# A change to a kernel

A Trainium2 kernel in Tile. Each change is traced through the code before it is run; then its result is given, and at the end why.

## The inputs

From the reference program:

~~~python
D_MODEL = 1024
BATCH = 1
SEQ = 1024
DEPTH = 1
CHUNK = 64
BAND_CHUNKS = 9
ATTN_HEADS = 8
HEAD_DIM = 64
ATTN_WIDTH = ATTN_HEADS * HEAD_DIM
POOL_WINDOWS = (2, 4, 8, 16)
POOL_GROUPS = len(POOL_WINDOWS)
POOL_WIDTH = D_MODEL // 2
POOL_GROUP_DIM = POOL_WIDTH // POOL_GROUPS
MAX_REL_DIST = 256
N_REL = 2 * MAX_REL_DIST + 1
D_FF = 2816
CONV_WIDTH = 3
N_BRANCH = 2
IN_WIDTH = 3 * ATTN_WIDTH + POOL_WIDTH + N_BRANCH * D_MODEL
EPS = 1e-6
kernel_name = "hybrid_chunk_attn_pool_sandwich"
_drawn_inputs = setup_inputs
def setup_inputs(seed: int = 0) -> dict:
    key = jax.random.key(seed)
    ks = jax.random.split(key, 20)
    f32 = jnp.float32
    def nrm(k, shape, s):
        return jax.random.normal(k, shape, f32) * s
    return {
        "x": jax.random.normal(ks[0], (BATCH, SEQ, D_MODEL), f32),
        "norm_mix_pre": 1.0 + nrm(ks[1], (DEPTH, D_MODEL), 0.05),
        "w_in": nrm(ks[2], (DEPTH, D_MODEL, IN_WIDTH), D_MODEL ** -0.5),
        "b_gate": nrm(ks[3], (DEPTH, N_BRANCH * D_MODEL), 0.01),
        "rel_bias": nrm(ks[4], (DEPTH, ATTN_HEADS, N_REL), 0.1),
        "w_attn_out": nrm(ks[5], (DEPTH, ATTN_WIDTH, D_MODEL), ATTN_WIDTH ** -0.5),
        "w_pool_group": nrm(ks[6], (DEPTH, POOL_GROUPS, POOL_GROUP_DIM, POOL_GROUP_DIM), POOL_GROUP_DIM ** -0.5),
        "pool_scale": 1.0 + nrm(ks[7], (DEPTH, POOL_WIDTH), 0.1),
        "w_pool_out": nrm(ks[8], (DEPTH, POOL_WIDTH, D_MODEL), POOL_WIDTH ** -0.5),
        "w_o": nrm(ks[9], (DEPTH, D_MODEL, D_MODEL), D_MODEL ** -0.5),
        "norm_mix_post": 1.0 + nrm(ks[10], (DEPTH, D_MODEL), 0.05),
        "norm_ffn_pre": 1.0 + nrm(ks[11], (DEPTH, D_MODEL), 0.05),
        "w_up": nrm(ks[12], (DEPTH, D_MODEL, 2 * D_FF), D_MODEL ** -0.5),
        "conv_w": nrm(ks[13], (DEPTH, CONV_WIDTH, 2 * D_FF), CONV_WIDTH ** -0.5),
        "conv_b": nrm(ks[14], (DEPTH, 2 * D_FF), 0.01),
        "w_down": nrm(ks[15], (DEPTH, D_FF, D_MODEL), D_FF ** -0.5),
        "norm_ffn_post": 1.0 + nrm(ks[16], (DEPTH, D_MODEL), 0.05),
    }
def setup_inputs(seed=0):
    import zlib
    import numpy as np
    out = dict(_drawn_inputs(seed))
    spreads = {}
    factors = {'b_gate': 8.0, 'rel_bias': 6.42, 'conv_b': 7.049}
    for name, (base, spread) in spreads.items():
        noise = np.random.default_rng([zlib.crc32(name.encode()), seed]).standard_normal(out[name].shape)
        drawn = base * np.exp(spread * noise) if base else spread * noise
        out[name] = __import__('jax').numpy.asarray(drawn.astype(out[name].dtype))
    for name, factor in factors.items():
        out[name] = (out[name] * factor).astype(out[name].dtype)
    return out
~~~

## The kernel

This version passes the check below. Parts that the changes do not touch are left out, as marked.

~~~python
from contextlib import ExitStack
import numpy as np
import concourse.bass as bass
import concourse.tile as tile
from concourse import mybir
from concourse._compat import with_exitstack
from concourse.masks import make_identity
F32 = mybir.dt.float32
F32R = mybir.dt.float32r
AF = mybir.ActivationFunctionType
ALU = mybir.AluOpType
PSUM = bass.MemoryType.PSUM
DRAM = bass.MemoryType.DRAM
P = 128
S = 1024
D = 1024
H = 8
DH = 64
# ... lines 19 to 21 left out
EPS = 1e-6
C_BGATE = 0
C_PSCALE = 16
C_CB = 20
C_CW = 64
C_INV = 196
C_GAIN = 212
NCOL = 220
IN_PAIRS = (
    [(16 + m, 24 + m) for m in range(4)]
    + [(12, 13), (14, 15)]
    + [(8, 9), (10, 11)]
    + [(16 + m, 24 + m) for m in range(4, 8)]
# ... lines 35 to 41 stand in the diff
        if kw.get("space") is not DRAM:
            kw["reuse_waits"] = "tile"
        return st.enter_context(tc.tile_pool(name=name, bufs=bufs, **kw))
    const = pool(ctx, "const", 1)
    rawp = pool(ctx, "rawp", 6)
    wsp = pool(ctx, "wsp", 4)
    dram = ctx.enter_context(tc.tile_pool(name="dram", bufs=1, space=DRAM))
    q_d = dram.tile([4, 2, P, S], F32, name="q_d")
    k_d = dram.tile([4, 2, P, S], F32, name="k_d")
    v_d = dram.tile([4, 2, P, 1024], F32, name="v_d")
    u_d = dram.tile([4, P, S], F32, name="u_d")
    sig_d = dram.tile([16, P, S], F32, name="sig_d")
    tb_d = dram.tile([8, P, S], F32, name="tb_d")
    x1_d = dram.tile([8, P, D], F32, name="x1_d")
    g_d = dram.tile([NG, P, S], F32, name="g_d")
    cv = const.tile([P, NCOL], F32, name="cv")
    ident = const.tile([P, P], F32, name="ident")
    def raw_tile(name):
        return rawp.tile([P, 2048], F32, tag="raw", name=name)
    def split(hi, lo, src, eng=None):
        A.copy(hi, src)
        (eng or V).tensor_tensor(lo, src, hi.bitcast(F32), ALU.subtract)
    def mm3(ps, wh, wl, xh, xl, start, stop):
        n = len(wh)
        for i in range(n):
            for p, (a, b) in enumerate(((wh, xh), (wh, xl), (wl, xh))):
                nc.tensor.matmul(
                    ps, a[i], b[i],
                    start=start and i == 0 and p == 0,
                    stop=stop and i == n - 1 and p == 2,
                    skip_group_check=True,
                )
    def split_w(src, name, eng=None, place=None):
        if place is not None:
            wt = place()
            wh, wl = wt[:, 0], wt[:, 1]
        else:
            wh = wsp.tile([P, 4, P], F32R, tag="wh", name=f"wh_{name}")
            wl = wsp.tile([P, 4, P], F32R, tag="wl", name=f"wl_{name}")
        split(wh, wl, src, eng)
        return wh, wl
    def half_product(raw, X, psp, name, t, tag, evict, ns=1, ws=None, place=None, eng=None):
        w = raw.rearrange("p (f q k c) -> p f q k c", f=2, q=2, k=4)
        acc = [psp.tile([P, 512], F32, tag=tag, name=f"{name}_{f}{t}") for f in range(2)]
        ws = {} if ws is None else ws
        for n in range(ns):
            c = slice(n * 512 // ns, (n + 1) * 512 // ns)
            for i in range(2):
                for f in range(2):
                    if (f, i) not in ws:
                        ws[f, i] = split_w(w[:, f, i], f"{name}_{t}{i}{f}", eng, place)
                    wh, wl = ws[f, i]
                    th, tl = X[i, t]
                    mm3(acc[f][:, c], [wh[:, k] for k in range(4)], [wl[:, k] for k in range(4)],
                        [th[:, k, c] for k in range(4)], [tl[:, k, c] for k in range(4)], i == 0, i == 1)
        for f in range(2):
            evict(f, t, acc[f], None)
    def operands(tp, q, X=None):
        X = X or {}
        T = {f"B{i + 1}{j + 1}": x for (i, j), x in X.items()}
        def sp(name, src, tag=None, cols=False):
            tag = tag or name
            hi = tp.tile([P, 4, 512], F32R, tag=f"{tag}h", name=f"{name}h")
            lo = tp.tile([P, 4, 512], F32R, tag=f"{tag}l", name=f"{name}l")
            for c in range(2):
                s = (slice(None), slice(None), slice(256 * c, 256 * c + 256)) if cols else (
                    slice(None), slice(2 * c, 2 * c + 2))
                split(hi[s], lo[s], src[s], G if name in () else None)
            T[name] = (hi, lo)
            return hi, lo
        def sub(o, a, b, eng):
            for c in range(2):
                s = slice(2 * c, 2 * c + 2)
                eng.tensor_tensor(o[:, s], a[:, s], b[:, s], ALU.subtract)
# ... lines 116 to 129 left out
    class Pair:
        def __init__(self, raw, T, psp, tmp, name, evict, np_=6, eng=G):
            self.early, self.eng = False, eng
# ... lines 133 to 139 left out
        def st(self, n):
            return self.tmp.tile([P, 4, P], F32, tag="S", name=f"{n}_{self.name}", bufs=4)
        def pt(self, n):
            return self.tmp.tile([P, 512], F32, tag="pp", name=f"{n}_{self.name}", bufs=self.np_)
        def bank(self, n):
            return self.psp.tile([P, 512], F32, tag=n, name=f"{n}_{self.name}")
        def prod(self, ps, wsrc, tn, start, n):
            wh, wl = split_w(wsrc, f"{n}_{self.name}")
            th, tl = self.T[tn]
            mm3(ps, [wh[:, i] for i in range(4)], [wl[:, i] for i in range(4)],
                [th[:, i] for i in range(4)], [tl[:, i] for i in range(4)], start, True)
        def first(self):
# ... lines 152 to 171 left out
        def p12(self, w, c1):
            self.early, self.c1 = True, c1
            w = w.rearrange("p (q k c) -> p q k c", q=2, k=4)
            Z = self.bank("m")
            self.prod(Z, w[:, 0], "B11", True, "1")
            A.copy(c1, Z)
            Z = self.bank("m")
            self.prod(Z, w[:, 1], "B21", True, "2")
            self.evict(0, 0, Z, c1)
        def p2(self):
            Z = self.bank("Z")
            self.prod(Z, self.w12, "B21", True, "2")
            self.evict(0, 0, Z, self.c1)
        def p6(self):
            self.u2 = self.pt("u2")
            if self.early:
                self.X = self.bank("X")
# ... lines 189 to 191 left out
            else:
                A.copy(self.u2, self.X)
        def p3(self):
            self.prod(self.Y, self.s4, "B22", False, "3")
            self.evict(0, 1, self.Y, self.u2)
        def p7(self, last):
            self.prod(self.X, self.s3, "T3", False, "7")
            if last:
                self.c7 = self.pt("p7")
                A.copy(self.c7, self.X)
            self.evict(1, 1, self.X, self.c5)
        def p4(self, last):
            X, c = (self.bank("Z"), self.c7) if last else (self.X, self.c1 if self.early else None)
            self.prod(X, self.w22, "T4", last, "4")
            self.evict(1, 0, X, c)
    def run_pair(pair, after, hooks=(), begun=False):
# ... lines 208 to 215 left out
        if after is not None:
            after.first()
# ... lines 218 to 228 left out
    def rstd_of(r, ssq, tmp, n, off=eps):
        v = tmp.tile([P, n], F32, tag="rs_v", name="rs_v")
        s = tmp.tile([P, n], F32, tag="rs_s", name="rs_s")
        a = tmp.tile([P, n], F32, tag="rs_a", name="rs_a")
        V.tensor_scalar(v, ssq, 1.0 / D, off, ALU.mult, ALU.add)
        A.activation(s, ssq, AF.Sqrt, scale=1.0 / D, bias=off)
        V.reciprocal(r, s)
        if n == 1:
            V.scalar_tensor_tensor(a, r, r, v, ALU.mult, ALU.mult)
        else:
            V.tensor_tensor(a, r, r, ALU.mult)
            V.tensor_tensor(a, a, v, ALU.mult)
        V.tensor_scalar(a, a, -0.5, 1.5, ALU.mult, ALU.add)
        V.tensor_tensor(r, r, a, ALU.mult)
    def transpose_to(q, src, t, ps_tile, ev="AA"):
        js = slice((t % 4) * P, (t % 4) * P + P)
        for i in range(2):
            ps = ps_tile()
            for b in range(4):
                c = (4 * i + b) * P
                nc.tensor.transpose(ps[:, b * P:(b + 1) * P], src[:, c:c + P], ident)
            (A.copy if ev[i] == "A" else V.tensor_copy)(
                q[i, t // 4][:, :, js], ps.rearrange("p (k n) -> p k n", k=4))
    mx = [[], []]
    with ExitStack() as ph:
        Tp = pool(ph, "Tp1", 1)
        tmp = pool(ph, "tmp1", 2)
        psp = pool(ph, "ps1", 2, space=PSUM)
        raws = {}
        def load_win(pi):
            raws[pi] = raw_tile(f"win{pi}")
            nc.sync.dma_start(raws[pi], w_in[pi])
        def half_tile(name):
            return tmp.tile([P, 512], F32, tag="pp", bufs=6, name=name)
        def out_tile(f, dt=F32):
            return tmp.tile([P, 512], dt, tag="hl", bufs=4, name=f)
        def two(tag, name):
            return [Tp.tile([P, 4, 512], F32R, tag=tag + x, name=name + x) for x in "hl"]
        XR = {(0, 0): two("T1", "XR00")}
        xts = []
        for n, tag in enumerate(("B11h", "B11l", "B21h", "B21l")):
            x2 = Tp.tile([P, 2, D], F32, tag=tag, name=f"x{n}")
            xts += [x2[:, 0], x2[:, 1]]
        XR[1, 0] = two("T2", "XR10")
        sq = Tp.tile([P, D], F32, tag="B22h", name="sq")
# ... lines 274 to 293 stand in the diff
            nc.sync.dma_start(xts[n], xn[n])
        warm = const.tile([P, 1], F32, name="warm")
        G.memset(warm, 1.0)
        A.activation(warm, warm, AF.Sqrt)
# ... lines 298 to 341 stand in the diff
                V.scalar_tensor_tensor(x, x, gain(i, k), Rb[j], ALU.mult, ALU.mult)
        def evict_first(pi, t):
# ... lines 344 to 350 stand in the diff
        T = {}
        def operand(name, src):
            hi, lo = T[name] = two(name, name)
            for c in range(2):
                s = slice(2 * c, 2 * c + 2)
                split(hi[:, s], lo[:, s], src[:, s])
        def sub(o, a, b):
# ... lines 358 to 372 stand in the diff
                s = slice(512 * t, 512 * t + 512)
                if 8 <= b < 12:
                    if b not in vds:
                        vds[b] = tmp.tile([P, S], F32, tag="o", bufs=4, name=f"vd{b}")
                    d = vds[b][:, s]
                else:
                    d = half_tile(f"d{b}_{t}")
                if add is not None:
                    V.tensor_tensor(d, ps, add, ALU.add)
                elif b < 16:
# ... lines 383 to 391 stand in the diff
                    nc.sync.dma_start(u_d[b - 12][:, s], d)
                else:
                    c = C_BGATE + b - 16
                    A.activation(d, ps if add is None else d, AF.Sigmoid, bias=cv[:, c:c + 1])
                    A.dma_start(sig_d[b - 16][:, s], d)
            return evict
        def values(b):
            for t in range(2):
                pv = psp.tile([P, 512], F32, tag="m", name="vps")
                for i in range(4):
                    c = 512 * t + i * P
                    nc.tensor.transpose(pv[:, i * P:(i + 1) * P], vds[b][:, c:c + P], ident)
                pv = pv.rearrange("p (k h d) -> p k h d", k=4, h=2)
                vt = tmp.tile([P, 4, 2, 2, DH], F32R, tag="o", bufs=4, name="vt")
                split(vt[:, :, :, 0, :], vt[:, :, :, 1, :], pv)
                nc.sync.dma_start(v_d[b - 8, t], vt.bitcast(F32).rearrange("p k h a d -> p (k h a d)"))
        def pooled_load(m):
            u = tmp.tile([P, S], F32, tag="o", name=f"u{m}", bufs=4)
            nc.sync.dma_start(u, u_d[m])
            return u
        def pooled_path(m, u):
            w = POOL_WINDOWS[m]
            src = u
            step = 1
            while step < w:
                dst = tmp.tile([P, S], F32, tag="o", bufs=4, name=f"pl{m}_{step}")
                V.tensor_copy(dst[:, :step], src[:, :step])
                V.tensor_tensor(dst[:, step:], src[:, step:], src[:, :S - step], ALU.add)
                src = dst
                step *= 2
            e = w - 1
            V.tensor_tensor(src[:, :e], src[:, :e], cv[:, C_INV:C_INV + e], ALU.mult)
            V.tensor_tensor(src[:, :e], src[:, :e], u[:, :e], ALU.subtract)
            V.scalar_tensor_tensor(src[:, e:], src[:, e:], 1.0 / w, u[:, e:], ALU.mult, ALU.subtract)
            hi = tmp.tile([P, S], F32R, tag="o", bufs=4, name=f"pdh{m}")
            lo = tmp.tile([P, S], F32R, tag="o", bufs=4, name=f"pdl{m}")
            split(hi, lo, src)
            return hi, lo
        def pooled_out(m, hi, lo):
            wg = tmp.tile([P, P], F32, tag="S", bufs=4, name=f"wg{m}")
            nc.sync.dma_start(wg, w_pg[m])
            wgh = out_tile(f"wgh{m}", F32R)[:, :P]
            wgl = out_tile(f"wgl{m}", F32R)[:, :P]
            split(wgh, wgl, wg)
            for j in range(2):
                s = slice(512 * j, 512 * j + 512)
                ps = psp.tile([P, 512], F32, tag="m", name=f"mxp{m}")
                mm3(ps, [wgh], [wgl], [hi[:, s]], [lo[:, s]], True, True)
                mo = half_tile(f"mo{m}")
                A.activation(mo, ps, AF.Identity, scale=cv[:, C_PSCALE + m:C_PSCALE + m + 1])
                split(*(mx[x][m // 2][:, m % 2, s] for x in range(2)), mo)
        def pair_in(n, eng=G):
            p = Pair(raws.get(n), T, psp, tmp, f"i{n}", evict_in(IN_PAIRS[n]), 6, eng or G)
            return p
        vds, pd = {}, None
        for pi, fb in enumerate(IN_PAIRS):
            for n in (pi + 1, pi + 2):
                if n < len(IN_PAIRS) and n not in raws and pi >= 1 and (pi < 8 or n == pi + 1):
                    load_win(n)
            if pi in (9, 11):
                for x in range(2):
# ... lines 453 to 491 stand in the diff
                for n in (4, 5):
                    w = tmp.tile([P, 1024], F32, tag="o", bufs=4, name=f"w12_{n}")
                    nc.sync.dma_start(w, w_in[n][:, :1024])
                    c = out_tile(f"c1_{n}")
                    wh.append((w, c))
# ... lines 497 to 503 stand in the diff
                nxt.p2()
                operand("T1", q[0, 0])
                early = []
                for n in range(2):
                    p = pair_in(4 + n, None)
                    p.p12(*wh[n])
                    early.append(p)
                    if n == 0:
                        pair.first()
                        sub(q[0, 0], q[1, 1], q[0, 0])
                        operand("T2", q[0, 0])
                pair.sums()
# ... lines 516 to 518 left out
            elif pi == 2:
                nxt.first()
                pair.p6()
                operand("T3", q[0, 1])
                pair.p3()
                sub(q[1, 0], q[1, 0], q[0, 0])
                nxt.sums()
                pair.p7(False)
                operand("T4", q[1, 0])
                nxt.p5()
                pair.p4(False)
                pair = nxt
            else:
                after = early[pi - 3] if 3 <= pi < 5 else pair_in(pi + 1) if pi + 1 < len(IN_PAIRS) else None
                if after is not None and after.early:
# ... lines 534 to 539 stand in the diff
            if pd is not None:
                pooled_out(pi - 9, *pd)
            pd = pooled_path(pi - 8, u) if u is not None else None
    atp = ExitStack()
    ap_ = pool(atp, "atp", 1, side="right")
    ath = ap_.tile([P, 4, S], F32R, name="ath")
    atl = ap_.tile([P, 4, S], F32R, name="atl")
    wrp = pool(atp, "wrp", 2, side="right")
    def load_block(wsrc, m, name):
        wr = wrp.tile([P, 4, P], F32, tag="wr", name=f"wr_{name}{m}")
        nc.sync.dma_start(wr, wsrc[m])
        return wr
    def out_block(wr, m, xh, xl, ps_tile, name, eng=None):
        wh, wl = split_w(wr, f"{name}{m}", eng)
        r = []
        for j in range(2):
            s = slice(512 * j, 512 * j + 512)
            ps = ps_tile(s)
            mm3(ps, [wh[:, i] for i in range(4)], [wl[:, i] for i in range(4)],
                [xh[:, i, s] for i in range(4)], [xl[:, i, s] for i in range(4)], True, True)
            r.append((s, ps))
        return r
    yas = {}
    def load_ya(m):
        st = wrp.tile([P, 2, S], F32, tag="ya", name=f"ya{m}", bufs=3)
        nc.sync.dma_start(st[:, 0], sig_d[m])
        nc.sync.dma_start(st[:, 1], tb_d[m])
# ... lines 567 to 576 stand in the diff
                              v_d[m].rearrange("t p n -> p t n"))
            vvs[m] = vv
        def load_head(h):
# ... lines 580 to 587 stand in the diff
                o = slice(64 * i, 64 * i + 64)
                nc.sync.dma_start(qs[o].bitcast(F32), q_d[m, i][r])
                nc.sync.dma_start(kh[o].bitcast(F32), k_d[m, 0][r])
                nc.sync.dma_start(kl[o].bitcast(F32), k_d[m, 1][r])
            bt = atn.tile([P, 640], F32, tag="bt", name=f"bt{h}")
            nc.sync.dma_start(bt, bias[h])
            e = G if h else V
            e.memset(bt[0:64, 576:640], -1e30)
# ... lines 596 to 603 stand in the diff
            qs, kh, kl, bt = heads[h]
            pes = []
            for a in range(2):
                j = 2 * J + a
                n = min(P * (j + 1), 640)
                k0 = max(0, P * j - 512)
                pst = psS.tile([P, 1024], F32, tag="s", name="pst")
                if n == 640:
                    for c in range(2):
                        for x, kk in enumerate((kh, kl)):
                            nc.tensor.matmul(
                                pst[:, 512 * c:512 * c + 320], qs[:, j * P:(j + 1) * P],
                                kk[:, k0 + 320 * c:k0 + 320 * c + 320],
# ... lines 617 to 619 left out
                else:
                    nn = max(n, 256)
                    for x, kk in enumerate((kh, kl)):
                        nc.tensor.matmul(pst[:, :nn], qs[:, j * P:(j + 1) * P], kk[:, :nn],
# ... lines 624 to 626 left out
                sm = atn.tile([P, 640], F32, tag="sm", name="sm", bufs=3)
                so = sm.rearrange("p (c n) -> p c n", c=2) if n == 640 else sm[:, :n]
                st = atn.tile([P, 4], F32, tag="st", name="st", bufs=6)
                V.tensor_tensor_reduce(so, sv, bv, -1.0, 3e38, ALU.add, ALU.min, st[:, 0:1])
                pe = atn.tile([P, 640], F32, tag="pe", name="pe", bufs=6)
                A.activation(pe[:, :n], sm[:, :n], AF.Exp, scale=-1.0, bias=st[:, 0:1],
                             accum_out=st[:, 1:2])
                V.reciprocal(st[:, 2:3], st[:, 1:2])
                G.tensor_scalar(pe[:, :n], pe[:, :n], st[:, 2:3], 1.0, ALU.mult, ALU.mult)
                pes.append((pe, n // P))
            return pes
        def transposed(J, pes):
# ... lines 639 to 648 left out
            for runs in banks:
                tp = psT.tile([P, 512], F32, tag="t", name="tp")
                c = 0
                for pe, b0, n, s0, a in runs:
                    for b in range(b0, b0 + n):
                        nc.tensor.transpose(tp[:, c * P:(c + 1) * P], pe[:, b * P:(b + 1) * P], ident)
# ... lines 655 to 662 left out
                for c, n, (hi, lo) in moves:
                    split(hi, lo, tp[:, c * P:(c + n) * P].rearrange("p (b q) -> p b q", b=n))
        avs = {}
        def values_of(h, J):
            m, e = h // 2, h % 2
            vv = vvs[m]
# ... lines 669 to 673 left out
            for s in slots:
                kb = 2 * J - 4 + s
                for x, t in enumerate(PT[J % 2]):
# ... lines 677 to 681 left out
            r = slice(64 * e, 64 * e + 64)
            o = slice(64 - 64 * e, 128 - 64 * e)
            sm2 = atn.tile([P, 512], F32, tag="sm2", name="sm2")
            A.copy(sm2[r], f[o])
            V.tensor_tensor(sm2[r], f[r], sm2[r], ALU.add)
            qsl = slice(256 * J - 256, 256 * J + 256)
            split(ath[r, m, qsl], atl[r, m, qsl], sm2[r], G)
        def yb_units():
            for m in range(8):
                sg, wr = ybs[m]
                wh, wl = split_w(wr, f"yb{m}", G if m else V)
                for j in range(2):
                    s = slice(512 * j, 512 * j + 512)
                    ps = psf.tile([P, 512], F32, tag="yb", name="ybp")
                    for i in (0, 2):
                        mm3(ps, [wh[:, k] for k in (i, i + 1)], [wl[:, k] for k in (i, i + 1)],
# ... lines 698 to 700 left out
                        if i == 2:
                            V.tensor_tensor(sg[:, s], ps, sg[:, s], ALU.mult)
                            if j:
                                nc.sync.dma_start(tb_d[m], sg)
                                if m < 6:
                                    load_yb(m + 2)
                        yield
        load_head(0)
        load_yb(0)
        load_pair(0)
        load_head(1)
        load_yb(1)
        PT = []
        for i in range(2):
            pth = atn.tile([P, 6, 256], F32R, name=f"pth{i}", bufs=1)
            ptl = atn.tile([P, 6, 256], F32R, name=f"ptl{i}", bufs=1)
            for t in (pth, ptl):
                G.memset(t[:, 0, 128:256].bitcast(F32), 0.0)
# ... lines 719 to 725 stand in the diff
            if i < len(steps):
                h, J = steps[i]
                if J == 0 and 0 < h < 7:
                    load_head(h + 1)
                    if h % 2:
                        load_pair(h // 2 + 1)
                pend[i] = scores(h, J)
            if 1 <= i <= len(steps):
                transposed(steps[i - 1][1], pend.pop(i - 1))
            for _ in range(NU[i]):
                next(units, None)
            if i >= 2:
                values_of(*steps[i - 2])
        load_ya(0)
        load_ya(1)
        for _ in units:
# ... lines 742 to 746 left out
    mix = [[[(mp if j else home).tile([P, 4, 512], F32R, tag=f"m{i + 1}{x}", name=f"mix{j}{i}{x}")
             for i in range(2)] for x in "hl"] for j in range(2)]
    wopa = pool(mixp, "wopa", 4)
    wo = []
    def load_wo(k2):
        raw = raw_tile(f"wo{k2}")
        nc.sync.dma_start(raw.rearrange("p (k n) -> p k n", k=2),
                          w_o[2 * k2:2 * k2 + 2].rearrange("k p n -> p k n"))
        return raw
    def split_wo(raw, wop, eng=None):
        for k in range(2):
            hi = wop.tile([P, D], F32R, tag="woh", name="woh")
            lo = wop.tile([P, D], F32R, tag="wol", name="wol")
            split(hi, lo, raw[:, k * D:(k + 1) * D], eng)
            wo.append((hi, lo))
    with ExitStack() as ph:
        psy = pool(ph, "psy", 2, space=PSUM)
        wraw = []
        for m in range(8):
# ... lines 766 to 769 left out
            sg, tb, wr = yas[m]
            y = psy.tile([P, S], F32, tag="y", name="y")
            out_block(wr, m, ath, atl, lambda s: y[:, s], "ya", G)
            for s in (slice(0, S),) if m < 7 else (slice(0, 512), slice(512, S)):
                V.tensor_tensor(sg[:, s], y[:, s], sg[:, s], ALU.mult)
                V.tensor_tensor(tb[:, s], sg[:, s], tb[:, s], ALU.add)
# ... lines 776 to 786 left out
    def load_wup(g):
        raws[g] = raw_tile(f"wup{g}")
        nc.sync.dma_start(raws[g], w_up[g])
    q = {(i, j): raw_tile(f"h2_{i}{j}").rearrange("p (k n) -> p k n", k=4)
         for i, j in ((0, 0), (1, 0), (0, 1), (1, 1))}
    psu = pool(upp, "psu", 2, space=PSUM, side="right")
    acc0 = []
    with ExitStack() as ph:
        tmp = pool(ph, "tmp4", 2, side="right")
        psw = pool(ph, "psw", 2, space=PSUM)
        pst4 = pool(ph, "pst4", 2, space=PSUM)
        gp = tmp.tile([P, D], F32, name="gp", bufs=1)
        gf = tmp.tile([P, D], F32, name="gf", bufs=1)
        nc.sync.dma_start(gp, gains[1:2].to_broadcast([P, D]))
        nc.sync.dma_start(gf, gains[2:3].to_broadcast([P, D]))
        xts = {}
        def load_x(t):
            xts[t] = tmp.tile([P, D], F32, tag="xt", name=f"xt{t}", bufs=3)
            nc.sync.dma_start(xts[t], xn[t])
        pss = []
        def norms(t, xt, ps):
            st = tmp.tile([P, 4], F32, tag="st4", name=f"st{t}")
            x1 = tmp.tile([P, D], F32, tag="x1", name=f"x1_{t}", bufs=1)
            tg = tmp.tile([P, D], F32, tag="tg", name=f"tg{t}", bufs=1)
            A.activation(x1, ps, AF.Square, accum_out=st[:, 0:1])
            V.tensor_tensor(tg, ps, gp, ALU.mult)
            rstd_of(st[:, 1:2], st[:, 0:1], tmp, 1)
            V.scalar_tensor_tensor(x1, tg, st[:, 1:2], xt, ALU.mult, ALU.add)
# ... lines 815 to 821 left out
        X = {}
        def first(i):
            hi = home.tile([P, 4, 512], F32R, tag=f"m{i + 1}h", name=f"B{i + 1}1h")
            lo = home.tile([P, 4, 512], F32R, tag=f"m{i + 1}l", name=f"B{i + 1}1l")
# ... lines 826 to 832 left out
        for t in range(8):
            if 0 < t < 7:
                load_x(t + 1)
            xt = xts[t]
            ps = psw.tile([P, D], F32, tag="wo", name=f"wops{t}")
# ... lines 838 to 858 left out
    KH = NG // 2
    CH = (range(0, 4), range(4, 8), range(8, KH))
    blk = {}
    def load_chunk(name, c, place=None):
# ... lines 863 to 869 left out
        if name[0] == "a":
            src = g_d[KH * j + ks[0]:KH * j + ks[0] + n, :, 512 * i:512 * i + 512]
        else:
            src = w_dn[KH * i + ks[0]:KH * i + ks[0] + n, :, 512 * j:512 * j + 512]
        nc.sync.dma_start(t, src.rearrange("k p n -> p k n"))
        blk.setdefault(name, []).extend(t[:, k] for k in range(n))
    def split_a(src, n):
        hi, lo = split_w(src.rearrange("p (k c) -> p k c", k=4), n)
        return hi.rearrange("p k c -> p (k c)"), lo.rearrange("p k c -> p (k c)")
    with ExitStack() as ph:
        Tp = pool(ph, "Tp5", 1)
        tmp = pool(ph, "tmp5", 2)
        psp = pool(ph, "ps5", 2, space=PSUM)
        X, quadrant, rest = operands(Tp, q, X)
# ... lines 884 to 898 left out
        def conv(g, f):
# ... lines 900 to 902 left out
            A.activation(c, hu, AF.Identity, scale=cv[:, C_CW + 88 + b:C_CW + 89 + b],
                         bias=cv[:, C_CB + b:C_CB + b + 1])
# ... lines 905 to 914 left out
        for g in range(NG):
# ... lines 916 to 923 left out
            if g == 0:
# ... lines 925 to 928 left out
                ws = {}
# ... lines 930 to 934 left out
                T = rest()
# ... lines 936 to 957 left out
    with ExitStack() as ph:
# ... lines 959 to 961 left out
        def place(shape, dt, tag, name=None):
# ... lines 963 to 974 left out
        X = [psd.tile([P, 512], F32, name=f"X{t}") for t in range(4)]
        Y = [psd.tile([P, 512], F32, name=f"Y{t}") for t in range(4)]
        def split_b(src, n):
            hi = ring.tile([P, 512], F32R, tag="bh", name=f"bh_{n}")
            lo = ring.tile([P, 512], F32R, tag="bl", name=f"bl_{n}")
# ... lines 980 to 985 left out
        def prod(ps, a, b, n, start, sums=(), ks=range(KH)):
            for k in ks:
                for eng, o, x, y, op in sums:
                    eng.tensor_tensor(o[k], x[k], y[k], op)
                oa, ob = split_a(a[k], f"{n}a{k}"), split_b(b[k], f"{n}b{k}")
                for t in range(4):
                    prod_t(ps, t, [oa], [ob], start and k == 0, k == KH - 1)
        SUB, ADD = ALU.subtract, ALU.add
        with tc.high_priority():
# ... lines 995 to 999 left out
        for t in range(4):
            A.copy(p1[:, t], X[t])
        prod(Y, a12, b21, "p2", True)
        for t in range(4):
            V.tensor_tensor(p1[:, t], Y[t], p1[:, t], ADD)
        prod(Y, a11, b12, "p7", True, ((V, b12, b22, b12, SUB), (V, a11, a11, a21, SUB)))
        for t in range(4):
            A.copy(p7[:, t], Y[t])
        prod(X, a11, b12, "p6", False, ((V, b12, b11, b12, ADD), (V, a11, a22, a11, SUB)))
        u2 = raw_tile("u2").rearrange("p (t n) -> p t n", t=4)
        for t in range(4):
            A.copy(u2[:, t], X[t])
        gp = raw_tile("gp6")
        sq = gp[:, D:D + 512]
        gp = gp[:, :D]
        nc.sync.dma_start(gp, gains[3:4].to_broadcast([P, D]))
        prod(Y, a22, b21, "p4", False, ((V, b21, b21, b12, SUB), (V, a12, a12, a11, SUB)))
        for t in range(4):
            V.tensor_tensor(u2[:, t], Y[t], u2[:, t], ADD)
# ... lines 1019 to 1022 left out
        for t in (4, 6, 0, 2):
            x1 = raw_tile(f"x1_{t}").rearrange("p (t n) -> p t n", t=2)
# ... lines 1025 to 1027 left out
        lt = [place([P, 4, 512], F32R, tag, f"last_{tag}") for tag in ("a22_0", "a22_1", "b21_0", "b21_1")]
        lt = [[x[:, i] for i in range(4)] for x in lt]
        for i, tag in enumerate(("a22_2", "b21_2")):
            x = place([P, 3, 512], F32R, tag, f"last_{tag}")
# ... lines 1032 to 1039 left out
        h = (slice(0, 512), slice(512, 1024))
        def stat(tt, c, src):
            if tt not in st:
                st[tt] = ring.tile([P, 4], F32, tag="st6", name=f"st6_{tt}", bufs=8)
            A.activation(sq, src, AF.Square, accum_out=st[tt][:, c:c + 1])
            if c == 0:
                V.tensor_scalar(st[tt][:, 2:3], st[tt][:, 0:1], 1.0 / D, EPS, ALU.mult, ALU.add)
        def finish(tt, o):
            s = st[tt]
            rstd_of(s[:, 3:4], s[:, 1:2], ring, 1, s[:, 2:3])
            for c in range(2):
                V.scalar_tensor_tensor(o[c], o[c], s[:, 3:4], x1s[tt][:, h[c]], ALU.mult, ALU.add)
                nc.sync.dma_start(out[tt][:, h[c]], o[c])
        for t in range(4):
            for c, x in enumerate((u2, p7)):
                stat(t + 4, c, x[:, t])
                V.tensor_tensor(x[:, t], x[:, t], gp[:, h[c]], ALU.mult)
            finish(t + 4, (u2[:, t], p7[:, t]))
        for t in range(4):
            stat(t, 0, p1[:, t])
            V.tensor_tensor(p1[:, t], p1[:, t], gp[:, h[0]], ALU.mult)
        c12 = place([P, 4, 512], F32, "a21_0", "c12")
        for t in range(4):
            prod_t(X, t, [(lah[i], lal[i]) for i in range(5)],
                   [(lbh[i], lbl[i]) for i in range(5)], False, True)
            stat(t, 1, X[t])
            V.tensor_tensor(c12[:, t], X[t], gp[:, h[1]], ALU.mult)
            if t:
                finish(t - 1, (p1[:, t - 1], c12[:, t - 1]))
        finish(3, (p1[:, 3], c12[:, 3]))
def _layout(inp):
    a = {k: np.asarray(v) for k, v in inp.items()}
    x = a["x"][0]
    r = {}
    r["xn"] = x.reshape(8, P, D)
    r["xt"] = x.reshape(2, 512, 2, 4, P).transpose(2, 0, 4, 3, 1)
    def pairs(w, pr):
        nb = w.shape[1] // P
# ... lines 1078 to 1083 stand in the diff
    r["cols"] = np.concatenate([
        a["b_gate"][0].reshape(16, P),
        a["pool_scale"][0].reshape(4, P), a["conv_b"][0].reshape(44, P), cw, inv,
        a["norm_mix_pre"][0].reshape(8, P)], 0).T
    idx = np.clip(np.arange(P)[:, None] + 512 - np.arange(640)[None, :], -256, 256) + 256
    r["bias"] = a["rel_bias"][0][:, idx]
    def blocks(w):
        return w.reshape(4, P, 8, P).transpose(2, 1, 0, 3)
    r["w_ao"] = blocks(a["w_attn_out"][0])
    r["w_pg"] = a["w_pool_group"][0]
    r["w_po"] = blocks(a["w_pool_out"][0])
    r["w_o"] = a["w_o"][0].reshape(8, P, D)
    r["gains"] = np.concatenate([a["norm_mix_pre"], a["norm_mix_post"], a["norm_ffn_pre"], a["norm_ffn_post"]], 0)
    r["w_up"] = pairs(a["w_up"][0], [(i, NG + i) for i in range(NG)])
    r["w_dn"] = a["w_down"][0].reshape(NG, P, D)
    return {k: np.ascontiguousarray(v) for k, v in r.items()}
def kernel(**inputs):
# ... lines 1101 to 1109 left out
    with tile.TileContext(nc) as tc:
        trunk(tc, *args)
    r = run_bass_kernel_spmd(nc, [arrays], core_ids=[0])
    return r.results[0]["out_0_dram"].reshape(1, S, D)
~~~

## The check

Each version is built for the chip and then run in the instruction-level simulator with its race detector on. The run must end, and the outputs must be finite and agree with the reference within bounds. A version can fail by a data race, a semaphore race, a deadlock, NaN or inf, wrong values, a read of memory that it has not written, or a refusal by the build. The simulator fills memory that was never written with NaN and refuses most reads of bytes that still belong to an earlier tile. Tile gives a tile its slot at its first write; tiles of one tag take their slots in the order in which the code first writes them, while other ready work may be reordered; a deadlock over slots is found when the kernel is built.

## Change 1, to the kernel above

~~~diff
--- before.py
+++ after.py
@@ -35,7 +35,7 @@
     + [(0, 4), (1, 5), (2, 6), (3, 7)]
 )
 @with_exitstack
-def trunk(ctx, tc, xn, xt, w_in, cols, bias, w_ao, w_pg, w_po, w_o, gains, w_up, w_dn, out):
+def trunk(ctx, tc, xn, xt, w_first, w_in, cols, bias, w_ao, w_pg, w_po, w_o, gains, w_up, w_dn, out):
     nc = tc.nc
     A, V, G = nc.scalar, nc.vector, nc.gpsimd
     def pool(st, name, bufs, **kw):
@@ -274,20 +274,18 @@
         Tp.tile([P, D], F32, tag="B22l", name="b22l")
         XR[0, 1] = two("T3", "XR01")
         XR[1, 1] = two("T4", "XR11")
-        wr = [raw_tile(f"win{pi}") for pi in range(2)]
-        wv = [w.rearrange("p (f q k c) -> p f q (k c)", f=2, q=2, k=4) for w in wr]
-        wd = [w_in[pi].rearrange("p (f q n) -> p f q n", f=2, q=2) for pi in range(2)]
+        wr = [raw_tile(f"wfirst{i}").rearrange("p (k n) -> p k n", k=4) for i in range(2)]
         q = {(i, j): raw_tile(f"xq{i}{j}").rearrange("p (k n) -> p k n", k=4)
              for j in range(2) for i in range(2)}
-        nc.sync.dma_start(q[0, 0][:, 0:2], xt[0, 0][:, 0:2])
-        nc.sync.dma_start(cv, cols)
-        nc.sync.dma_start(wv[0][:, 0, 0], wd[0][:, 0, 0])
-        nc.sync.dma_start(q[0, 0][:, 2:4], xt[0, 0][:, 2:4])
-        nc.sync.dma_start(wv[0][:, 1, 0], wd[0][:, 1, 0])
-        nc.sync.dma_start(wv[1][:, :, 0], wd[1][:, :, 0])
-        nc.sync.dma_start(q[1, 0], xt[1, 0])
-        for pi in range(2):
-            nc.sync.dma_start(wv[pi][:, :, 1], wd[pi][:, :, 1])
+        for tag in "mYXZ":
+            psp.tile([P, 512], F32, tag=tag, name=f"bank{tag}")
+        A.dma_start(cv, cols)
+        for c in (slice(0, 1), slice(1, 2), slice(2, 4)):
+            nc.sync.dma_start(q[0, 0][:, c], xt[0, 0][:, c])
+            A.dma_start(wr[0][:, c], w_first[0][:, c])
+        for c in (slice(0, 2), slice(2, 4)):
+            nc.sync.dma_start(q[1, 0][:, c], xt[1, 0][:, c])
+            nc.sync.dma_start(wr[1][:, c], w_first[1][:, c])
         for i in range(2):
             nc.sync.dma_start(q[i, 1], xt[i, 1])
         for n in range(8):
@@ -298,44 +296,36 @@
         make_identity(nc, ident)
         def gain(i, k):
             return cv[:, C_GAIN + 4 * i + k:C_GAIN + 4 * i + k + 1]
-        def split_raw(i, j):
+        def split_raw(i, j, k):
             hi, lo = XR[i, j]
-            for k in range(4):
-                A.activation(hi[:, k], q[i, j][:, k], AF.Identity, scale=gain(i, k))
-                V.scalar_tensor_tensor(lo[:, k], q[i, j][:, k], gain(i, k), hi[:, k].bitcast(F32),
-                                       ALU.mult, ALU.subtract)
+            A.activation(hi[:, k], q[i, j][:, k], AF.Identity, scale=gain(i, k))
+            V.scalar_tensor_tensor(lo[:, k], q[i, j][:, k], gain(i, k), hi[:, k].bitcast(F32),
+                                   ALU.mult, ALU.subtract)
         ws, acc = {}, {}
-        def split_in(pi, i):
-            w = wr[pi].rearrange("p (f q k c) -> p f q k c", f=2, q=2, k=4)
-            place = (lambda: tmp.tile([P, 2, 4, P], F32R, tag="o", name="w0s", bufs=4)) if pi == 0 else None
-            for f in range(2):
-                ws[pi, f, i] = split_w(w[:, f, i], f"i{pi}_{i}{f}", None, place)
-        def half_in(pi, t, i, tag, fs=range(2)):
-            for f in fs:
-                if i == 0:
-                    acc[pi, t, f] = psp.tile([P, 512], F32, tag=tag, name=f"i{pi}_{f}{t}")
-                wh, wl = ws[pi, f, i]
-                th, tl = XR[i, t]
-                mm3(acc[pi, t, f], [wh[:, k] for k in range(4)], [wl[:, k] for k in range(4)],
-                    [th[:, k] for k in range(4)], [tl[:, k] for k in range(4)], i == 0, i == 1)
+        def split_first(i, k):
+            place = (lambda: tmp.tile([P, 2, 4, P], F32R, tag="o", name="w0s", bufs=4)) if i == 0 else None
+            ws[i, k] = split_w(wr[i][:, k].rearrange("p (b c) -> p b c", b=4), f"first{i}{k}", None, place)
+        def bank(b, t, tag):
+            acc[b, t] = psp.tile([P, 512], F32, tag=tag, name=f"i_{b}{t}")
+        def products(bs, t, i, k):
+            wh, wl = ws[i, k]
+            th, tl = XR[i, t]
+            for p, (w, x) in enumerate(((wh, th), (wh, tl), (wl, th))):
+                for b in bs:
+                    nc.tensor.matmul(acc[b, t], w[:, b], x[:, k], start=i == k == p == 0,
+                                     stop=i == 1 and k == 3 and p == 2, skip_group_check=True)
         ssq = tmp.tile([P, 8], F32, tag="ssq", name="ssq", bufs=1)
         rst = tmp.tile([P, 8], F32, tag="rst", name="rst", bufs=1)
         Rb = {}
-        def squares(j):
-            for t in range(4 * j, 4 * j + 4):
-                A.activation(sq, xts[t], AF.Square, accum_out=ssq[:, t:t + 1])
-        def scales(j):
-            s = slice(4 * j, 4 * j + 4)
-            rstd_of(rst[:, s], ssq[:, s], tmp, 4)
-        def spread(j):
-            s = slice(4 * j, 4 * j + 4)
-            bc = tmp.tile([P, 4, P], F32, tag="S", name=f"bc{j}", bufs=4)
-            V.tensor_copy(bc, rst[:, s].unsqueeze(2).to_broadcast([P, 4, P]))
-            ps = psp.tile([P, 512], F32, tag="m", name=f"rps{j}")
-            for t in range(4):
-                nc.tensor.transpose(ps[:, t * P:(t + 1) * P], bc[:, t], ident)
-            Rb[j] = out_tile(f"R{j}")
-            V.tensor_copy(Rb[j], ps)
+        def spread():
+            for j in range(2):
+                bc = tmp.tile([P, 4, P], F32, tag="S", name=f"bc{j}", bufs=4)
+                V.tensor_copy(bc, rst[:, 4 * j:4 * j + 4].unsqueeze(2).to_broadcast([P, 4, P]))
+                ps = psp.tile([P, 512], F32, tag="m", name=f"rps{j}")
+                for t in range(4):
+                    nc.tensor.transpose(ps[:, t * P:(t + 1) * P], bc[:, t], ident)
+                Rb[j] = out_tile(f"R{j}")
+                A.copy(Rb[j], ps)
         def normalise(i, j):
             for k in range(4):
                 x = q[i, j][:, k]
@@ -344,7 +334,7 @@
             for f in range(2):
                 b = IN_PAIRS[pi][f]
                 d = half_tile(f"d{b}_{t}")
-                V.tensor_tensor(d, acc[pi, t, f], Rb[t], ALU.mult)
+                V.tensor_tensor(d, acc[2 * pi + f, t], Rb[t], ALU.mult)
                 c = C_BGATE + b - 16
                 A.activation(d, d, AF.Sigmoid, bias=cv[:, c:c + 1])
                 A.dma_start(sig_d[b - 16][:, 512 * t:512 * t + 512], d)
@@ -358,15 +348,15 @@
             for c in range(2):
                 s = slice(2 * c, 2 * c + 2)
                 V.tensor_tensor(o[:, s], a[:, s], b[:, s], ALU.subtract)
-        def store_split(hd, ld, src, eng, scale=None):
-            hi, lo = out_tile("hi", F32R), out_tile("lo", F32R)
+        def store_split(dst, src, eng, scale=None):
+            d = tmp.tile([P, 2, 512], F32R, tag="o", bufs=4, name="hl")
+            hi, lo = d[:, 0], d[:, 1]
             if scale is None:
                 split(hi, lo, src)
             else:
                 A.activation(hi, src, AF.Copy, scale=scale)
                 V.scalar_tensor_tensor(lo, src, scale, hi.bitcast(F32), ALU.mult, ALU.subtract)
-            eng.dma_start(hd, hi.bitcast(F32))
-            eng.dma_start(ld, lo.bitcast(F32))
+            eng.dma_start(dst.rearrange("a p n -> p a n"), d.bitcast(F32))
         def evict_in(fb):
             def evict(f, t, ps, add):
                 b = fb[f]
@@ -383,9 +373,9 @@
                     A.copy(d, ps)
                 eng = G if fb == IN_PAIRS[-1] else nc.sync
                 if b < 4:
-                    store_split(q_d[b, 0][:, s], q_d[b, 1][:, s], d, eng, DH ** -0.5)
+                    store_split(q_d[b][:, :, s], d, eng, DH ** -0.5)
                 elif b < 8:
-                    store_split(k_d[b - 4, 0][:, s], k_d[b - 4, 1][:, s], d, eng)
+                    store_split(k_d[b - 4][:, :, s], d, eng)
                 elif b < 12:
                     pass
                 elif b < 16:
@@ -453,39 +443,35 @@
                     mx[x].append(rawp.tile([P, 2, S], F32R, tag="raw", name=f"mx{x}{pi}"))
             u = pooled_load(pi - 8) if 8 <= pi < 12 else None
             if pi == 0:
-                split_raw(0, 0)
-                split_in(0, 0)
-                half_in(0, 0, 0, "X")
-                split_in(1, 0)
-                half_in(1, 0, 0, "Y")
-                split_raw(1, 0)
-                split_in(0, 1)
-                half_in(0, 0, 1, "X")
-                split_in(1, 1)
-                half_in(1, 0, 1, "Y")
+                kk = [(i, k) for i in range(2) for k in range(4)]
+                for b, tag in enumerate("XXYY"):
+                    bank(b, 0, tag)
+                for i, k in kk:
+                    split_raw(i, 0, k)
+                    split_first(i, k)
+                    products(range(4), 0, i, k)
                 load_win(2)
                 load_win(3)
-                for i in range(2):
-                    split_raw(i, 1)
-                with tc.high_priority():
-                    for j in range(2):
-                        squares(j)
-                        scales(j)
-                half_in(0, 1, 0, "Z", (0,))
-                spread(0)
-                for n in range(2):
-                    evict_first(n, 0)
-                half_in(0, 1, 0, "Z", (1,))
-                half_in(0, 1, 1, "Z", (0,))
+                for b in range(2):
+                    bank(b, 1, "Z")
+                for i, k in kk:
+                    split_raw(i, 1, k)
+                for t in range(8):
+                    A.activation(sq, xts[t], AF.Square, accum_out=ssq[:, t:t + 1])
+                rstd_of(rst, ssq, tmp, 8)
+                for n, (i, k) in enumerate(kk):
+                    products(range(2), 1, i, k)
+                    if n == 5:
+                        spread()
+                evict_first(1, 0)
                 for i in range(2):
                     normalise(i, 0)
-                spread(1)
-                half_in(0, 1, 1, "Z", (1,))
-                half_in(1, 1, 0, "Y")
-                half_in(1, 1, 1, "Y")
-                for i in range(2):
-                    normalise(i, 1)
-                evict_first(0, 1)
+                evict_first(0, 0)
+                for b in (2, 3):
+                    bank(b, 1, "Y")
+                for b in (2, 3):
+                    for i, k in kk:
+                        products((b,), 1, i, k)
             elif pi == 1:
                 pair, nxt = pair_in(2, V), pair_in(3, V)
                 wh = []
@@ -497,7 +483,10 @@
                 operand("B11", q[0, 0])
                 pair.p1()
                 operand("B21", q[1, 0])
+                evict_first(0, 1)
                 pair.p2()
+                for i in range(2):
+                    normalise(i, 1)
                 nxt.p1()
                 evict_first(1, 1)
                 sub(q[0, 0], q[0, 1], q[0, 0])
@@ -534,6 +523,8 @@
                     after.weights(raws[pi + 1])
                 run_pair(pair, after, (), pi < 6)
                 pair = after
+            if pi == 13:
+                A.activation(warm, warm, AF.Exp)
             if 7 <= pi < 9:
                 for b in IN_PAIRS[pi - 1]:
                     values(b)
@@ -567,10 +558,10 @@
         yas[m] = st[:, 0], st[:, 1], load_block(w_ao, m, "ya")
     with ExitStack() as ph:
         atn = pool(ph, "attn", 2)
+        psS = pool(ph, "psS", 2, space=PSUM)
         psT = pool(ph, "psT", 2, space=PSUM)
         psf = pool(ph, "psf", 1, space=PSUM)
-        psS = pool(ph, "psS", 2, space=PSUM)
-        vvs, heads, ybs, sgs = {}, {}, {}, {}
+        vvs, heads, ybs = {}, {}, {}
         def load_pair(m):
             vv = rawp.tile([P, 8, 2, 2, DH], F32R, tag="raw", name=f"vv{m}")
             (G if m else nc.sync).dma_start(vv.bitcast(F32).rearrange("p (t k) h a d -> p t (k h a d)", t=2),
@@ -580,8 +571,6 @@
             m, e = h // 2, h % 2
             r = slice(e * 64, e * 64 + 64)
             qs = atn.tile([P, S], F32R, tag="qs", name=f"qs{h}")
-            if h == 0:
-                sgs[0] = atn.tile([P, S], F32, tag="sg", name="sgb0")
             kh = atn.tile([P, S], F32R, tag="kh", name=f"kh{h}")
             kl = atn.tile([P, S], F32R, tag="kl", name=f"kl{h}")
             for i in range(2):
@@ -596,8 +585,9 @@
             e.memset(bt[64:128, 0:64], -1e30)
             heads[h] = qs, kh, kl, bt
         def load_yb(m):
-            wr = load_block(w_po, m, "yb")
-            sg = sgs[m] if m in sgs else atn.tile([P, S], F32, tag="sg", name=f"sgb{m}")
+            wr = atn.tile([P, 4, P], F32, tag="wy", name=f"wr_yb{m}")
+            nc.sync.dma_start(wr, w_po[m])
+            sg = atn.tile([P, S], F32, tag="sg", name=f"sgb{m}")
             nc.sync.dma_start(sg, sig_d[8 + m])
             ybs[m] = sg, wr
         def scores(h, J):
@@ -719,7 +709,7 @@
                 G.memset(t[:, 5, 0:128].bitcast(F32), 0.0)
             PT.append((pth, ptl))
         units = yb_units()
-        NU = [0, 1, 1, 2] * 7 + [0, 1, 1, 1, 1, 0]
+        NU = [2, 1, 1, 1, 0, 1, 1, 2] + [0, 1, 1, 2] * 5 + [0, 1, 1, 1, 1, 1]
         steps = [(h, J) for h in range(H) for J in range(4)]
         pend = {}
         for i in range(len(steps) + 2):
@@ -1078,6 +1068,8 @@
         w = w.reshape(2, 4, P, nb, P)
         w = w[:, :, :, np.array(pr)]
         return w.transpose(3, 2, 4, 0, 1, 5).reshape(len(pr), P, 2048)
+    r["w_first"] = a["w_in"][0].reshape(2, 4, P, -1, P)[:, :, :, np.array(IN_PAIRS[:2]).ravel()].transpose(
+        0, 2, 1, 3, 4).reshape(2, P, 4, 512)
     r["w_in"] = pairs(a["w_in"][0], IN_PAIRS)
     inv = np.broadcast_to((1.0 / np.arange(1, 17)).astype(np.float32)[:, None], (16, P))
     cw = a["conv_w"][0].reshape(3 * 44, P)
~~~

### Trace

1. The hunks in order.
- `trunk` gains the argument `w_first`.
- Prologue: `wr` becomes two `raw` tiles viewed [P,4,512], four unwritten PSUM tiles named for tags m, Y, X, Z, and loads split over the SP and ACT queues.
- `split_raw` works per k. `split_first`, `bank` and `products` replace `split_in` and `half_in`. `spread` does both j and evacuates with `A.copy`.
- `evict_first` indexes `acc[2*pi+f, t]`.
- `store_split` uses one [P,2,512] tile of tag `o` and one DMA, and its two callers follow.
- The `pi == 0` body is reordered. `evict_first(0,1)` and `normalise(i,1)` move into `pi == 1`.
- An Exp on `warm` at `pi == 13`.
- `psS` opens first, `sgs` is dropped, `load_yb` takes a new tag `wy` in `atn`, and `NU` changes.
- `_layout` gains `w_first`.

2. Layout. `w_in` reshapes to (q, k, p, block 32, c). `IN_PAIRS[:2]` ravels to 16, 24, 17, 25. The transpose gives (q, p, k, b, c), reshaped to (2, P, 4, 512). So `wr[i][:, k]` viewed `p (b c)` holds rows 512i+128k.. of block b. `evict_first(pi, t)` reads `acc[2*pi+f]`: pair 0 is (16,24) = b 0,1, and pair 1 is (17,25) = b 2,3. The bias column uses `IN_PAIRS[pi][f]`, the same block. The lines of `kernel` that build `args` are left out. `w_first` is inserted after `xt` in both the dict and the signature.

3. Loads. `wr[0]` gets k slices 0:1, 1:2, 2:4 and `wr[1]` gets 0:2, 2:4. `q[0,0]` and `q[1,0]` are covered likewise. All are fp32 to fp32 with no cast, so ACT and SP may issue them. `cv` is loaded on ACT before `gain` is read. Tag `raw`: 2 `wr` + 4 `q` = 6 = bufs. `load_win(2)` needs a freed slot. `wr[0]` frees after `split_first(0,3)` and `wr[1]` after `split_first(1,3)`. Can those splits finish without the wins? Step 4 answers this.

4. Slots of `ws`. For i=0, k=0..3 there are four tiles of tag `o` (bufs 4), 2·4·128·4 = 4096 B each. For i=1 there are four `wh` and four `wl` tiles in `wsp` (bufs 4). All eight are written in the first loop with no wait on a release, which closes step 3. They stay live until the last `products((3,), 1, i, k)`. Does anything those products wait on need `o`, `wh` or `wl`?
- `spread` uses `S`, `m` and `hl`. `evict_first` uses `pp`. Neither touches those tags.
- `acc[2,1]` and `acc[3,1]` need Y slots, which `evict_first(1,0)` frees by reading `acc[2,0]` and `acc[3,0]`. That call needs `Rb[0]` from `spread` and precedes them in the code.
- The `w12` tiles (tag `o`) of `pi == 1` are written later than everything that frees them.

5. PSUM slots. Four tags × 2 bufs × 2 KiB make 8 banks. The four dummy tiles are never written, so they take no slot, and they use tags already present.
- X: `acc[0,0]` and `acc[1,0]`, freed by `evict_first(0,0)`.
- m: `rps0` and `rps1`, freed by the copies.
- Z: `acc[0,1]` and `acc[1,1]`, held until `evict_first(0,1)`, which now stands after `pair.p1()`. `p2` opens `self.bank("Z")`, and the eviction is the line before `pair.p2()`.
- Y: `acc[2,1]` and `acc[3,1]`, held until `evict_first(1,1)` after `nxt.p1()`, a position the diff does not move.

The body of `p1` is left out, so its tag is not printed. Its counterpart `p12` uses `m`, which is free here.

6. Accumulation. `start=i == k == p == 0` is a chained comparison, true only at (0,0,0), once for each b. Each b has its own full-bank tile. The Trainium skill, "PSUM — Partial Sum Buffer", states that a first matmul clears written-bits only in its own bank, so interleaving b=0..3 harms no other group.
- Each bank takes 8·3 = 24 matmuls, and `stop` falls at (1,3,2).
- For `(b,)` alone, the start fires again on the fresh tile.
- The stationary `w[:, b]` is [128,128] and the moving `x[:, k]` is [128,512], both F32R.
- The transposes at n == 5 go to `m` banks while the Z groups are open, which are different banks.

7. Statistics. Eight squares fill `ssq[:, 0:8]`. `rstd_of(rst, ssq, tmp, 8)` takes the `else` branch with [P,8] tiles and writes all of `rst` before `spread`. Token tile 4j+t goes to columns 128t of `Rb[j]`. `A.copy` reads PSUM and writes fp32 SBUF, which is legal.

8. Moved `normalise(i,1)`. It overwrites `q[i,1]` in place, after all `split_raw(i,1,k)` reads in `pi == 0`. Is `q[·,1]` read unnormalised in `pi == 1`? The first printed reads are `sub(q[0,0], q[0,1], q[0,0])` and later `sub(q[0,0], q[1,1], q[0,0])`, both below the new loop. `operand("B11", q[0,0])` follows `normalise(i,0)`.

Tag `hl` (bufs 4) holds `R0`, `R1`, `c1_4` and `c1_5`. The `c1` tiles are first written in `p12`. `Rb[1]` is last read at `evict_first(1,1)`, before those writes.

9. `store_split`. `d` is 2·512·4 = 4096 B, equal to the existing `o` size. `q_d[b][:, :, s]` is [2,P,512], rearranged on the DRAM side to p a n, matching `d`. Both halves are written before the DMA. Can tag `o` jam?
- Pairs 12 to 15 (q/k) come after the early pairs, with `vds` consumed by `values` at pi 7 and 8.
- `run_pair` at pi=11 calls `after.first()` for pair 12, and those lines are left out.
- Live then are `u3` and the `hi`/`lo` of the previous `pd`, which is three of four. The fourth slot is not needed by the evictions of pair 11: its blocks 23 and 31 go through `half_tile` (tag `pp`).
- `pooled_path(3,u)` runs after `pooled_out` has read the old pair. Its chain holds u, src and dst, then u, src, hi and lo. `u` is last read before `split`, so four slots suffice.
- At pi=12 `hi`/`lo` hold two slots until `pooled_out(3)`. The `hl` stores cycle through the other two, each freed by its own DMA.

10. `warm`: memset to 1.0, Sqrt gives 1.0, Exp gives 2.718. It is finite and unread elsewhere.

11. Attention. The PSUM total is unchanged by pool order. `wy` adds 2 × 2048 B. The SBUF total cannot be formed from the printed lines.

`NU` has 8+20+6 = 34 = 32+2 entries. Its sum is 9+20+5 = 34, against 32 before. The generator yields 8·2·2 = 32 times, and `next(units, None)` absorbs the last two calls.

`load_yb(m+2)` is issued after block m's last matmul and the `tb_d[m]` store. `wy` is freed by `split_w`, and `sg` by that store, so 2 bufs suffice. `load_ya(0)` reads `tb_d[0]`, written at the fourth unit. `mx` was fully written by pi=12.

12. No printed line gives a wrong index, an unwritten read or a slot cycle. The remaining exposure is, in order: a slot deadlock from the Z banks held into `pi == 1`, tag `o` pressure, then SBUF room for `wy`. The riskiest new access is `p2`'s Z bank, closed by `evict_first(0, 1)` standing directly before `pair.p2()`. The version is forecast to pass.

Verdict before the run: it passes the check (chance of passing: 73 in 100).

### Result

The version passed the check.

## Why change 1 passed

A near version deadlocked:

~~~text
DeadlockException: Deadlock detected!
Tile Z_i2_502 (needed by I-507, InstMatmult from kernel.py::68) is waiting for a slot of tag 'Z' of pool 'ps1' (bufs=2); all of that tag's slots are held by i_01_289, i_11_290.
Tile Y_i2_687 (needed by I-693, InstMatmult from kernel.py::68) is waiting for a slot of tag 'Y' of pool 'ps1' (bufs=2); all of that tag's slots are held by i_21_415, i_31_416.
Tile wh_7_i2_770 (needed by I-772, InstTensorCopy from kernel.py::62) is waiting for a slot of tag 'wh' of pool 'wsp' (bufs=4); all of that tag's slots are held by wh_2_i2_503, wh_2_i3_569, wh_3_i2_742, wh_5_i2_689.
[cut]
~~~

From that version to this one:

~~~diff
--- before.py
+++ after.py
@@ -484,8 +484,8 @@
                 pair.p1()
                 operand("B21", q[1, 0])
+                evict_first(0, 1)
                 pair.p2()
                 for i in range(2):
                     normalise(i, 1)
-                evict_first(0, 1)
                 nxt.p1()
                 evict_first(1, 1)
~~~

The tightest place is PSUM tag `Z` in pool `ps1`, `bufs=2`. In `pi == 0` the loop `for b in range(2): bank(b, 1, "Z")` opens `acc[0,1]` and `acc[1,1]`, whose first `products` take both slots. Their only reader is `evict_first(0, 1)`, which this change moves into `pi == 1`. `p2` opens a third tile with `Z = self.bank("Z")`. The rule comes from the check: a tile gets its slot at its first write, and a slot cycle is found at the build. Here `evict_first(0, 1)` stands directly before `pair.p2()`, so both slots are released first.

In the near version that call came after `pair.p2()`. Its message has `Z_i2_502`, needed by the matmul `I-507`, waiting on slots held by `i_01_289` and `i_11_290`, which are those two accumulators. The message as printed does not name the edge that closes the cycle. The printed code supplies one through tag `pp`: `p2` ends in an eviction whose `d`, a `half_tile` of tag `pp`, is first written from the unallocated bank, while the `V.tensor_tensor` of `evict_first` that frees `Z` first writes a later `half_tile` of the same tag. Tiles of one tag are first written in code order, so that eviction cannot run ahead of the one in `p2`. The `Y` and `wh` waits likely follow from the same stall. Before the change, `evict_first(0, 1)` closed `pi == 0`, ahead of any `p2`. Neither version was run on a chip here.

The trace in hindsight. The forecast was right. Step 5 decided it: both `Z` slots are held until `evict_first(0,1)`, "the line before `pair.p2()`", and step 12 ranked that access first, as the near version's message confirms. 

Step 2 rested on the left-out `args` lines, step 5 on the left-out body of `p1` with `p12` as a stand-in, and step 9 on the left-out bodies of `first` and `run_pair`. Step 11 could not form the SBUF total. The pass settles these for the build and simulator: tag `o` does not jam, `wy` fits, and `p1` and `nxt.p1()` run while both `Y` slots are still held.

To carry over. When a change moves the eviction of PSUM accumulators later in the code, count the live tiles of their tag against `bufs`. If all slots are held, check that the eviction is written before the next first write of that tag.
